# A change to a kernel

A Trainium2 kernel in Tile. Each change is traced through the code before it is run; then its result is given, and at the end why.

## The inputs

From the reference program:

~~~python
D_MODEL = 1024
BATCH = 1
SEQ = 128
DEPTH = 2
DEC_BATCH = 1
DEC_SEQ = 1024
PAST_LEN = 128
GRID_W = 64
RWKV_HEAD = 64
N_RWKV = 4
D_RWKV = N_RWKV * RWKV_HEAD
LORA_W = 64
LORA_A = 64
GN_EPS = 64e-5
MLA_HEADS = 8
MLA_NOPE = 64
MLA_ROPE = 32
MLA_V = 64
D_MLA = MLA_HEADS * MLA_V
Q_RANK = 256
KV_RANK = 128
ROPE_BASE = 10000.0
ROPE_PAIRS_AXIS = MLA_ROPE // 4
SOFTMAX_SCALE = (MLA_NOPE + MLA_ROPE) ** -0.5
Q_BLOCK = 128
LRU_BLOCKS = 4
LRU_BLOCK = 64
D_LRU = LRU_BLOCKS * LRU_BLOCK
CONV_W = 4
CONV_LEFT = 2
LRU_C = 8.0
IN_SIZES = (D_RWKV, D_RWKV, D_RWKV, D_RWKV, Q_RANK, KV_RANK, MLA_ROPE, D_MLA, D_LRU, D_LRU)
D_IN = sum(IN_SIZES)
D_MIX = D_RWKV + D_MLA + D_LRU
ALPHA = (2 * DEPTH) ** 0.25
OUT_INIT = (8 * DEPTH) ** -0.25
LN_EPS = 1e-5
kernel_name = "hybrid_rwkv7_mla_rglru_diffusion_step"
~~~

The reference program's inputs, by name, type and shape:

~~~text
x_prompt: float32 [1, 128, 1024]
x_sample: float32 [1, 1024, 1024]
state_rwkv: float32 [1, 2, 2, 4, 64, 64]
cache_mla_ckv: float32 [1, 2, 128, 128]
cache_mla_krope: float32 [1, 2, 128, 32]
state_lru: float32 [1, 2, 2, 256]
c: float32 [1, 1024]
c_ctx: float32 [1024]
w_mod: float32 [2, 1024, 3072]
b_mod: float32 [2, 3072]
w_in: float32 [2, 1024, 2464]
rw_w0: float32 [2, 2, 256]
rw_w1: float32 [2, 2, 1024, 64]
rw_w2: float32 [2, 2, 64, 256]
rw_a0: float32 [2, 2, 256]
rw_a1: float32 [2, 2, 1024, 64]
rw_a2: float32 [2, 2, 64, 256]
rw_kk: float32 [2, 256]
rw_ka: float32 [2, 256]
rw_rk: float32 [2, 4, 64]
rw_lnx_g: float32 [2, 256]
rw_lnx_b: float32 [2, 256]
mla_qnorm: float32 [2, 256]
mla_wuq: float32 [2, 256, 768]
mla_kvnorm: float32 [2, 128]
mla_wukv: float32 [2, 128, 1024]
lru_conv_w: float32 [2, 4, 256]
lru_conv_b: float32 [2, 256]
lru_wa: float32 [2, 2, 4, 64, 64]
lru_ba: float32 [2, 2, 256]
lru_wx: float32 [2, 2, 4, 64, 64]
lru_bx: float32 [2, 2, 256]
lru_lambda: float32 [2, 2, 256]
w_out: float32 [2, 1024, 1024]
ln_g: float32 [2, 1024]
ln_b: float32 [2, 1024]
~~~

## The kernel

This version passes the check below. Parts that the changes do not touch are left out, as marked.

~~~python
import math
from contextlib import ExitStack
import numpy as np
import concourse.bass as bass
import concourse.tile as tile
from concourse import bass_utils, mybir
from concourse._compat import with_exitstack
F32 = mybir.dt.float32
F32R = mybir.dt.float32r
AF = mybir.ActivationFunctionType
ALU = mybir.AluOpType
AX = mybir.AxisListType
ADD, SUB, MUL, POW, MAX = ALU.add, ALU.subtract, ALU.mult, ALU.pow, ALU.max
L = 2
D = 1024
NS = 1024
NP = 128
NT = NS + NP
NTILE = NT // 128
KT = D // 128
# ... lines 21 to 23 left out
H = 8
# ... lines 25 to 28 left out
SM_SCALE = 96 ** -0.5
LWS = -0.5 * math.exp(-0.5)
NKS = 128 + NS
CQ_AT = 4
ORDER = (2,3,8,0,1,4,5,6,7)
PROMPT_AT = ((0, 0), (9, 4))
XW = 1154
V_BM, V_W0, V_A0, V_KK, V_KA, V_RK, V_QN, V_KVN = 0, 24, 28, 32, 34, 36, 38, 40
# ... lines 37 to 42 stand in the diff
                  wukv_in, lruw_in, wout_in, st_in, ckvc_in, krc_in,
                  x_out, st_out, ckv_out, kr_out, lru_out, dbg=None, layers=L):
    nc = tc.nc
    dbg = dbg or {}
    PS = bass.MemoryType.PSUM
    cp = ctx.enter_context(tc.tile_pool(name="cp", bufs=1))
# ... lines 49 to 56 stand in the diff
        return sb.tile(shape, dt, name=f"{tag}_{uid[0]}", tag=tag, bufs=bufs or BUFS[tag])
    def shaped(v, shape):
        names = "abcdefg"[:len(shape) - 1]
        if len(names) == 1:
            return v
        return v.rearrange(f"p ({' '.join(names)}) -> p {' '.join(names)}", **dict(zip(names[:-1], shape[1:-1])))
    def W(tag, shape, dt=F32):
        n = int(np.prod(shape[1:]))
        return shaped(T(tag, [128, WORDS.get(tag, 512)], dt)[: shape[0], :n], shape)
    def cut(t, at, shape):
        return shaped(t[: shape[0], at:at + int(np.prod(shape[1:]))], shape)
    PB = {"a": 2, "b": 2, "pv": 1, "cx": 1, "rw": 2}
    def P(tag="a"):
        uid[0] += 1
        return pp.tile([128, 512], F32, name=f"ps_{tag}_{uid[0]}", tag=tag, bufs=PB[tag])
    dma = nc.sync.dma_start
    mm = nc.tensor.matmul
    act = nc.scalar.activation
    vtt, vts, vstt = nc.vector.tensor_tensor, nc.vector.tensor_scalar, nc.vector.scalar_tensor_tensor
    gtt = nc.gpsimd.tensor_tensor
    def tap(name, ap, idx=None):
        if name in dbg:
            dma(dbg[name] if idx is None else dbg[name][idx], ap)
# ... lines 80 to 92 left out
    two = cp.tile([128, 64], F32, name="two")
    nc.vector.memset(two, 2.0)
    def rsqrt(out, in_, n, eps, tag="sm"):
        t = T(tag, [128, 16])
        nc.vector.tensor_scalar(t[:, :n], in_, float(eps), None, op0=ADD)
        gtt(out, t[:, :n], nhalf.to_broadcast([128, n]), op=POW)
# ... lines 99 to 102 left out
    ct = T("sm", [128, 16])
    act(ct, cT.rearrange("p a b -> p (a b)"), AF.Tanh, scale=0.5)
    vstt(ct, ct, 1.0, cT.rearrange("p a b -> p (a b)"), ADD, MUL)
    nc.vector.tensor_scalar(cS[:, :, 0:2], ct.rearrange("p (a b) -> p b a", a=2), 0.5, None, op0=MUL)
    def dram(shape, name, bufs=1):
        uid[0] += 1
        return dr.tile(shape, F32, name=f"{name}_{uid[0]}", tag=name, bufs=bufs)
    x1_d = dram([NT, D], "x1_d")
    def mm3(ps, pairs):
        n = len(pairs)
        for i_, (ah, al, bh, bl) in enumerate(pairs):
            mm(ps, lhsT=ah, rhs=bh, start=i_ == 0, stop=False)
            mm(ps, lhsT=ah, rhs=bl, start=False, stop=False)
            mm(ps, lhsT=al, rhs=bh, start=False, stop=i_ == n - 1)
    def load_split(dst_h, dst_l, src):
        n = src.shape[2]
        for o in range(0, n, 128):
            m = min(128, n - o)
            for k in range(0, KT, 4):
                raw = W("kp", [128, 4, m])
                dma(raw, src[:, k:k + 4, o:o + m])
                nc.scalar.copy(dst_h[:, k:k + 4, o:o + m], raw)
                vtt(dst_l[:, k:k + 4, o:o + m], raw, dst_h[:, k:k + 4, o:o + m], op=SUB)
    def adaln_begin(l):
        vec = sb.tile([128, NV], F32, name=f"vec{l}", tag="vec", bufs=2)
        dma(vec, vec_in[l])
        modT = sb.tile([128, 16, 2], F32, name=f"modT{l}", tag="modT", bufs=2)
        return vec, modT, dram([2, D], "grow_d", 2)
    def adaln(l, ada, n0, n1, tag, half_=None, pt=None):
        vec, modT, gate_row = ada
        cw = 256 if tag == "t" else 128
        kw = KT if tag == "t" else 4
        for n in range(n0, n1):
            for o in range(0, 256, cw) if half_ is None else [128 * half_]:
                wm = [W(tag, [128, kw, cw]) for _ in range(KT // kw)]
                for i, w in enumerate(wm):
                    dma(w, wmod_in[l, n, :, kw * i:kw * i + kw, o:o + cw])
                ps = P(pt or "a")
# ... lines 141 to 147 stand in the diff
                if n < 8:
                    m0 = 2 * n + o // 128
                    for j in range(nj):
                        mm(pm[:, 2 * j:2 * j + 2], lhsT=row[:, 128 * j:128 * j + 128], rhs=sel, start=True, stop=True)
                    vtt(modT[:, m0:m0 + nj, :], pm[:, 0:2 * nj].rearrange("p (j s) -> p j s", s=2),
# ... lines 153 to 159 stand in the diff
            nc.vector.tensor_scalar(modT[:, 8:16, :], modT[:, 8:16, :], 1.0, None, op0=ADD)
    def first_weights(l):
        wh, wl = W("t", [128, KT, 288], F32R), W("t", [128, KT, 288], F32R)
        load_split(wh, wl, wtk_in[l, :, :, 0:288])
        return wh, wl
    ada = adaln_begin(0)
    adaln(0, ada, 0, 8, "t")
    w1 = first_weights(0)
    for l in range(layers):
# ... lines 169 to 172 left out
        hv = sb.tile([128, 24], F32, name=f"hv{l}", tag="hv", bufs=2)
# ... lines 174 to 178 left out
        nc.vector.tensor_scalar(omk, kah, -1.0, 1.0, op0=MUL, op1=ADD)
        sp = sb.tile([128, 24], F32, name=f"sp{l}", tag="sp", bufs=2)
        lam = vec[:, V_LAM:V_LAM + 4]
        y_, z_, z2, p_, m4sp = (sp[:, 4 * i:4 * i + 4] for i in range(5))
        nc.vector.tensor_scalar(p_, lam, -1.0, None, op0=MUL)
        vtt(y_, lam, p_, op=ALU.min)
        act(y_, y_, AF.Exp)
        nc.vector.tensor_scalar(z_, y_, 2.0, None, op0=ADD)
        nc.vector.reciprocal(z_, z_)
        vtt(z_, z_, y_, op=MUL)
        vtt(z2, z_, z_, op=MUL)
        nc.vector.memset(m4sp, 1.0 / 17.0)
        for n_ in (15, 13, 11, 9, 7, 5, 3, 1):
            vtt(m4sp, m4sp, z2, op=MUL)
            nc.vector.tensor_scalar(m4sp, m4sp, 1.0 / n_, None, op0=ADD)
        vtt(m4sp, m4sp, z_, op=MUL)
        nc.vector.tensor_scalar(p_, p_, 0.0, -4.0, op0=MAX, op1=MUL)
        vstt(m4sp, m4sp, -8.0, p_, MUL, ADD)
        Ub = {}
        xs_ = {}
        def load_x(i):
            xs_[i] = [W("rw2", [128, 512]) for _ in range(2)]
            for j in range(2):
                dma(xs_[i][j], (x_in if l == 0 else x1_d)[128 * i:128 * i + 128, 512 * j:512 * j + 512])
        def make_u(i):
            b, bt = divmod(i, 3)
            if b not in Ub:
                Ub[b] = W("t", [128, KT, BLK], F32R), W("t", [128, KT, BLK], F32R)
            s = 0 if i < NS // 128 else 1
            st = T("sm", [128, 16])
            xh = xs_[i]
            for j in range(2):
                nc.vector.bn_stats(st[:, 6 * j:6 * j + 6], xh[j])
            mv = T("sm", [128, 16])
            nc.vector.bn_aggr(mv[:, 0:2], st[:, 0:12].rearrange("p (a b) -> p a b", a=2))
            rsqrt(mv[:, 2:3], mv[:, 1:2], 1, LN_EPS)
            cs = slice(128 * bt, 128 * bt + 128)
# ... lines 216 to 246 left out
        def u_tile(i):
            h_, l_ = Ub[i // 3]
            cs = slice(128 * (i % 3), 128 * (i % 3) + 128)
# ... lines 250 to 254 left out
        for n_, i in enumerate(ORDER):
# ... lines 256 to 318 left out
        for i in range(NTILE):
# ... lines 320 to 340 left out
            for j in range(2):
                h_, l_ = (t_[:, 128 * bt:128 * bt + 128] for t_ in cqs[b % 2][j])
# ... lines 343 to 365 left out
        def lru_piece(f, p):
# ... lines 367 to 371 left out
            st = lru[f]
# ... lines 373 to 375 left out
            for e in range(2):
# ... lines 377 to 381 left out
                tr, a_, q_ = W("rw2", [128, n]), W("rw2", [128, n]), W("rw2", [128, n])
# ... lines 383 to 413 left out
        ada_todo = [(l, ada, n, h_) for n in range(8, 12) for h_ in range(2)] if l == 0 else []
# ... lines 415 to 422 left out
        for n_, t in enumerate(order):
# ... lines 424 to 429 left out
            for j in range(NBLK):
                ps = P("a")
                bs = slice(BLK * j, BLK * j + BLK)
                cs = slice(6 * j, 6 * j + 6)
# ... lines 434 to 466 left out
            if t == FT_R + 1:
# ... lines 468 to 472 left out
                inv = T("smr", [128, 36])
# ... lines 474 to 481 left out
                for f in range(2):
                    for jj in range(NBLK):
                        ib = W("rw2", [128, 3, 128])
                        for eo in range(2):
                            src = inv_d[3 * jj:3 * jj + 3, f, eo, :]
# ... lines 487 to 494 left out
            ada_todo = ada_todo[1:] if n_ >= 0 else ada_todo
# ... lines 496 to 511 left out
        kt = [shaped(t_[:, 0:2 * NKS].bitcast(F32R), [128, 2, NKS]) for t_ in ktT]
        def val(i):
            return V0[:, i, :] if i < 6 else V1[:, 512 * (i - 6):512 * (i - 5)] if i < 9 else Vp
        for i in range(10):
            ps = P("a")
            ks = slice(128 * i, 128 * i + 128)
            mm3(ps, [(ckvh[:, ks], ckvl[:, ks], wv[0], wv[1])])
            nc.scalar.copy(val(i), ps)
        ktp = [t_[:, 2 * NKS:2 * NKS + 512].bitcast(F32R) for t_ in ktT]
# ... lines 521 to 523 left out
        for n_, (k_, n) in enumerate(ktz):
# ... lines 525 to 529 left out
        for o, n, src in ((0, 128, krc_in[l]), (128, 512, krT_d[:, 128:640]), (640, 512, krT_d[:, 640:1152]), (NKS, 128, krT_d[:, NKS:NKS + 128])):
            raw = W("pe", [128, 512])
            dma(raw[64:96, :n], src)
            for b in range(2):
                if o < NKS:
                    dh, dl, rr = kt[b][64:96, 0, o:o + n], kt[b][64:96, 1, o:o + n], raw[64:96, :n]
                else:
                    dh, dl = (k_[64:96, 256 * b:256 * b + 256].rearrange("p (h t) -> p h t", h=2) for k_ in ktp)
                    rr = raw[64:96, None, :n].to_broadcast([32, 2, n])
                nc.scalar.copy(dh, rr)
                vtt(dl, rr, dh, op=SUB)
        w2 = sb.tile([128, 2, 256], F32, name=f"w2_{l}", tag="w2", bufs=1)
        dma(w2, w2_in[l])
        lnx = sb.tile([128, 2, 2, 64], F32, name=f"lnx{l}", tag="lnx", bufs=1)
        for eo in range(2):
# ... lines 545 to 547 left out
        sets = [T("t", [128, 3072]) for _ in range(3)]
        s3, s4, s5 = (T("t", [128, 3072]) for _ in range(3))
        wsets = []
        for i in range(3):
            wsets.append(dict(
                ezr=cut(sets[i], 0, [128, 2, 2, 2, 2, 2, 64]),
                bkt=cut(sets[i], 2048, [128, 2, 2, 2, 2, 64]),
                abr=cut(s3, 1024 * i, [128, 2, 2, 2, 64]),
                tt=cut(s3, 1024 * i + 512, [128, 2, 2, 2, 64])))
# ... lines 557 to 559 left out
        svs = [cut(s5, 256 + 512 * i, [128, 2, 2, 2, 64]) for i in range(2)]
        U8 = [128, 2, 4, 64]
        Of, Bd, BdT, HT = cut(s5, 1280, U8), cut(V1, 1536, U8), cut(V1, 2048, U8), cut(V1, 2560, U8)
# ... lines 563 to 567 left out
        fl3 = lambda t: t.rearrange("p a b c -> p (a b c)")
        flat = lambda t: t.rearrange("p a b -> p (a b)")
        def prep_window(w, fc, bc):
            w.update(fc=fc, bc=bc)
            ezr, bkt, abr = w["ezr"], w["bkt"], w["abr"]
            abz = w["abz"] = W("abz", [128, 2, 2, 2, 64])
# ... lines 574 to 577 left out
            S8 = [128, 2, 2, 2, 64]
            tw, ta = W("rw2", S8), W("rw2", S8)
            for d in range(2):
                pl = P("rw")
                plv = pl.rearrange("p (a s f t) -> p a s f t", a=2, s=2, f=2)
                rows = slice(64 * d, 64 * d + 64)
# ... lines 584 to 592 stand in the diff
            f8 = lambda t: t.rearrange("p d s f t -> p (d s f) t")
            lw_, Lc = tw, W("rw2", S8)
            nc.vector.tensor_scalar(fl(lw_), fl(tw), LWS, LWS, op0=MUL, op1=ADD)
            nc.vector.tensor_tensor_scan(f2(Lc)[:, 0], rst, f2(lw_)[:, 0], 0.0, op0=MUL, op1=ADD)
            nc.vector.tensor_tensor_scan(f2(Lc)[:, 1, ::-1], rst, f2(lw_)[:, 1, ::-1], 0.0, op0=MUL, op1=ADD)
            eLx, eL, eLm = W("rw2", S8), lw_, Lc
            gtt(fl(eLx), fl(Lc), fl(lw_), op=SUB)
            act(fl(eLx), fl(eLx), AF.Exp)
            act(fl(eL), fl(Lc), AF.Exp)
            act(fl(eLm), fl(Lc), AF.Exp, scale=-1.0)
            wc = w["wc"] = T("wc", [128, 2, 2, 2], bufs=4)
# ... lines 604 to 606 left out
            kx = W("rw2", S8)
            for f in range(2):
                act(f4(kx)[:, :, f, :], f4(ta)[:, :, f, :], AF.Identity, scale=kah[:, f:f + 1], bias=omk[:, f:f + 1])
            vtt(f4(kx), f4(kx), k4, op=MUL)
            t1 = ta
            vstt(t1.rearrange("p d s f t -> p (d s) (f t)"), t1.rearrange("p d s f t -> p (d s) (f t)"), 1.0,
                 nkk4.rearrange("p a f t -> p a (f t)"), ADD, MUL)
            bk8 = bk.rearrange("p d s f o t -> p (d s f) o t")
            vstt(bk8[:, :, 1, :], f8(t1), -0.5, f8(eLm), MUL, MUL)
            for eo in range(2):
                R_ = slice(64 * eo, 64 * eo + 64)
                ez = ezr[R_, eo].rearrange("p d s f z t -> p (d s) f z t")
                vtt(ez[:, :, :, 0, :], nkk4[R_], f4(eLx)[R_], op=MUL)
                gtt(ez[:, :, :, 1, :], r4[R_], f4(eL)[R_], op=MUL)
                vtt(bk8[R_, :, 2 - 2 * eo, :], f8(kx)[R_], f8(eLm)[R_], op=MUL)
            bkf = bk.rearrange("p d s f o t -> p d s f (o t)")
            for s in range(2):
                for eo in range(2):
                    pa = P("rw")
                    R_ = slice(64 * eo, 64 * eo + 64)
                    K_ = slice(64 * (1 - eo), 64 * (1 - eo) + 64)
                    o = 64 * (1 - eo)
                    pav = pa.rearrange("p (d f c) -> p d f c", d=2, f=2)
                    for d in range(2):
# ... lines 631 to 636 stand in the diff
                    nc.scalar.copy(abz[R_, :, s], pav[R_, :, :, 0:64])
                    nc.scalar.copy(abr[R_, :, s], pav[R_, :, :, 64:128])
            for d in range(2):
                v_ = abr[:, d].rearrange("p s f t -> p (s f) t")
                gtt(v_, v_, mask[:, d, None, 64:128].to_broadcast([128, 4, 64]), op=MUL)
            for eo in range(2):
                pb = P("rw")
                pbv = pb.rearrange("p (d s f k) -> p d s f k", d=2, s=2, f=2)
                R_ = slice(64 * eo, 64 * eo + 64)
                o = 64 * (1 - eo)
                for d in range(2):
# ... lines 648 to 653 stand in the diff
            for d in range(2):
                for eo in range(2):
                    R_ = slice(64 * eo, 64 * eo + 64)
                    dst = N_d[d, 0, eo, 0:64, :]
                    dma(bass.AP(tensor=dst.tensor, offset=dst.offset, ap=[[64, 64], [2 * 4160, 4], [1, 64]]),
                        abz[R_, d].rearrange("p s f t -> p (s f) t"))
                    gtt(Of[R_, d].rearrange("p a (b c) -> p a b c", b=4), abz[R_, d].rearrange("p s f (b c) -> p (s f) b c", b=4),
                        omask[R_, d, None, :, None].to_broadcast([64, 4, 4, 16]), op=MUL)
            for d in range(2):
                src = N_d[d, 0, 0, 0:1, 0:1]
                dma(U_[96 * d:96 * d + 32], bass.AP(tensor=src.tensor, offset=src.offset, ap=[[1040, 32], [64, 16], [1, 16]]))
# ... lines 665 to 667 left out
            for t in range(15, 0, -1):
# ... lines 669 to 671 left out
                vtt(X[0:64, 0:t, t:16], X[0:64, 0:t, t:16], tv, op=ADD)
            nc.scalar.copy(XO[0:32], X[0:32])
            nc.vector.tensor_copy(flat(XO)[32:64], flat(X)[32:64, ::-1])
            nc.scalar.copy(XO[64:96], X[0:32].rearrange("p a b -> p b a"))
            nc.vector.tensor_copy(XO[96:128], X[32:64, ::-1, ::-1].rearrange("p a b -> p b a"))
            X_d = dram([2, 2, 4, 2, 64, 16], "X_d", 2)
            dma(X_d.rearrange("o d a e i j -> (o d a e i j)").rearrange("(p x) -> p x", p=128), flat(XO))
            for o in (1, 0):
                for eo in range(2):
                    dma(Bdc[64 * eo:64 * eo + 64, o], X_d[o, :, :, eo].rearrange("d a i j -> i (d a) j"))
# ... lines 682 to 687 stand in the diff
                for d in range(2):
                    for a in range(4):
                        for eo in range(2):
# ... lines 691 to 701 stand in the diff
            for d, c in ((0, w["fc"][s]), (1, w["bc"][s])):
                for eo in range(2):
                    dma(sv[half_(1 - eo), eo, d], v_d[64 * c:64 * c + 64, eo])
        def set_state(st, ST):
            sv = st[2]
            nc.scalar.copy(sv[0:64, 0], ST[0:64])
            nc.scalar.copy(sv[64:128, 1], ST[64:128])
# ... lines 709 to 715 stand in the diff
            v4 = lambda t: t.rearrange("p (d f v) -> p d f v", d=2, f=2)
            pR, pY = v4(pX[:, 0:256]), v4(pX[:, 256:512])
            if s:
                pR, pY = pY, pR
            pS, pN = pR, pY
# ... lines 721 to 755 stand in the diff
            dma(y, yr_d[0, c0:c0 + n].rearrange("c p f -> p c f"))
            dma(y1, yr_d[1, c0:c0 + n].rearrange("c p f -> p c f"))
            vtt(y, y, y1, op=ADD)
            st = T("gst", [128, 8, 6], bufs=1)
            mv = T("gmv", [128, 8, 2], bufs=1)
            rs = T("smr", [128, 16])
            yv = y.rearrange("p c (f v) -> p (c f) v", f=2)
            for i_ in range(g):
                nc.vector.bn_stats(st[:, i_], yv[:, i_])
            for i_ in range(g):
                nc.vector.bn_aggr(mv[:, i_], st[:, i_:i_ + 1])
            rsqrt(rs[:, 0:g], mv[:, 0:g, 1], g, GN_EPS, "smr")
            for i_ in range(g):
                vts(yv[:, i_], yv[:, i_], mv[:, i_, 0:1], rs[:, i_:i_ + 1], op0=SUB, op1=MUL)
            y4 = y.rearrange("p c (f v) -> p c f v", f=2)
            vtt(y4, y4, lnx[:, 0, None].to_broadcast([128, n, 2, 64]), op=MUL)
            gtt(y4, y4, lnx[:, 1, None].to_broadcast([128, n, 2, 64]), op=ADD)
            vt = W("rw2", [128, n, 128])
            for eo in range(2):
                dma(vt[64 * eo:64 * eo + 64], v_d[64 * c0:64 * (c0 + n), eo].rearrange("(c t) f v -> t c (f v)", t=64))
# ... lines 776 to 786 stand in the diff
                    R_ = slice(64 * eo, 64 * eo + 64)
                    vtt(gt[R_], ptv[0:64, 0:n, eo], gt[R_], op=MUL)
                dma(yT_d[c0 // 2:(c0 + n) // 2, :, f, :].rearrange("i p t -> p i t"),
                    gt.rearrange("p c t -> p (c t)").rearrange("p (i t) -> p i t", t=128))
        wins = [((16, 17), (17, 16))] + [((2 * i, 2 * i + 1), (15 - 2 * i, 14 - 2 * i)) for i in range(8)]
        STp = new_state()
# ... lines 793 to 830 stand in the diff
            b = h % 2
            hs = slice(64 * h, 64 * h + 64)
# ... lines 833 to 838 stand in the diff
        def prompt_keys(g):
            ps = P("a")
# ... lines 841 to 846 stand in the diff
        for pair in qs_:
            for t_ in pair:
                nc.gpsimd.memset(t_[96:128].bitcast(F32), 0.0)
        def prep_unit(u):
            h, q0 = u["h"], u["q0"]
            qh, qo = qs_[u["i"] % 3]
            ql = qo[0:96].bitcast(F32)
            for d_, r0, n in ((qn_d, 0, 64), (qr_d, 64, 32)):
                if q0 < NS:
                    dma(ql[r0:r0 + n], d_[n * h:n * h + n, q0:q0 + 512])
                else:
                    dma(ql[r0:r0 + n].rearrange("p (h t) -> p h t", h=4), d_[n * h:n * (h + 4), q0:].rearrange("(h p) t -> p h t", h=4))
            nc.scalar.copy(qh[0:96], ql)
            gtt(qo[0:96], ql, qh[0:96], op=SUB)
            mx = T("sm", [128, 16])
            m1 = T("sm", [128, 16])
            if q0 < NS:
                for qt in range(4):
                    qc = qh[0:96, 128 * qt:128 * qt + 128]
# ... lines 866 to 871 stand in the diff
                    nc.vector.tensor_copy(mx[:, qt:qt + 1], sc[:, 511:512])
                ps = P("b")
# ... lines 874 to 879 stand in the diff
                ps = P("b")
# ... lines 881 to 935 stand in the diff
                for e in range(2):
# ... lines 937 to 943 stand in the diff
                    i0 = (q0 + 256 * e) // 128
                    dma(yT_d[i0:i0 + 2, r0:r0 + 64, 2 + h // 2, :].rearrange("i p t -> p i t"),
                        gm[64 * e:64 * e + 64].rearrange("p (i t) -> p i t", t=128))
            else:
                dma(yT_d[NTILE - 1, :, 2 + h // 2:4 + h // 2, :], gm.rearrange("p (f t) -> p f t", f=2))
        us = [dict(h=h, q0=q0) for h in range(H) for q0 in (0, 512)]
        for at, h in PROMPT_AT:
# ... lines 951 to 975 stand in the diff
                    tt_ = W("pe", [128, 4, 128])
                    dma(tt_, yT_d[i, :, 4 * j:4 * j + 4])
                    dma(dbg["yT"][l, i, :, 4 * j:4 * j + 4], tt_)
        wo_h = [W("t", [128, 3, D], F32R) for _ in range(3)]
        wo_l = [W("t", [128, 3, D], F32R) for _ in range(3)]
        for k in range(KT):
            for j in range(2):
                raw = W("kp", [128, 512])
                js = slice(512 * j, 512 * j + 512)
                dma(raw, wout_in[l, 128 * k:128 * k + 128, js])
                nc.scalar.copy(wo_h[k // 3][:, k % 3, js], raw)
# ... lines 987 to 992 left out
        for s in range(2):
            dma(gb[:, s], gate_row[s:s + 1].to_broadcast([128, D]))
            gtt(gb[:, s], gb[:, s], lgb[:, 2], op=ADD)
        if l + 1 < layers:
            w1 = first_weights(l + 1)
        for i in ORDER:
            s = 0 if i < NS // 128 else 1
            yh, yl = [], []
            for j in range(2):
                yr = W("pe", [128, 4, 128])
                dma(yr, yT_d[i, :, 4 * j:4 * j + 4])
                h_, l_ = W("q", [128, 4, 128], F32R), W("kp", [128, 4, 128], F32R)
                nc.scalar.copy(h_, yr)
                gtt(l_, yr, h_, op=SUB)
                yh.append(h_)
                yl.append(l_)
            st = T("sm", [128, 16])
            zt = []
            for j in range(2):
                js = slice(512 * j, 512 * j + 512)
                xt = W("rw2", [128, 512])
                dma(xt, (x_in if l == 0 else x1_d)[128 * i:128 * i + 128, js])
                ps = P("a")
                mm3(ps, [(yh[k // 4][:, k % 4], yl[k // 4][:, k % 4], wo_h[k // 3][:, k % 3, js], wo_l[k // 3][:, k % 3, js]) for k in range(KT)])
                z = W("rw2", [128, 512])
                vtt(z, ps, gb[:, s, js], op=MUL)
                vstt(z, xt, ALPHA, z, MUL, ADD)
                nc.vector.bn_stats(st[:, 6 * j:6 * j + 6], z)
                zt.append(z)
            mv = T("sm", [128, 16])
            nc.vector.bn_aggr(mv[:, 0:2], st[:, 0:12].rearrange("p (a b) -> p a b", a=2))
            rsqrt(mv[:, 2:3], mv[:, 1:2], 1, LN_EPS)
            for j in range(2):
                js = slice(512 * j, 512 * j + 512)
# ... lines 1027 to 1031 left out
def _consts():
# ... lines 1033 to 1046 left out
    inv = (np.float32(10000.0) ** (-np.arange(8, dtype=np.float32) / np.float32(8))).astype(np.float32)
    row = np.repeat(np.arange(NS // 64), 64).astype(np.float32)
# ... lines 1049 to 1059 left out
def _layout(x_prompt, x_sample, state_rwkv, cache_mla_ckv, cache_mla_krope, state_lru, c, c_ctx,
# ... lines 1061 to 1063 left out
    A = np.asarray
    C = np.ascontiguousarray
# ... lines 1066 to 1075 left out
    kp = lambda w: w.reshape(w.shape[:-2] + (KT, 128, w.shape[-1])).swapaxes(-3, -2)
# ... lines 1077 to 1097 left out
    st = A(state_rwkv)[0].reshape(L, 2, 2, 2, 64, 64)
    st = C(st.transpose(0, 3, 5, 1, 2, 4).reshape(L, 128, 2, 2, 64))
# ... lines 1100 to 1110 left out
_OUTS = [(NT, D), (L, 128, 2, 2, 64), (L, 128, 128), (L, 128, 32), (L, 128, 4)]
def kernel(**inputs):
# ... lines 1113 to 1115 left out
    for name, a in zip(_NAMES, _layout(**inputs)):
        arrays[f"in_{name}_dram"] = a
        args.append(nc.dram_tensor(f"in_{name}_dram", a.shape, mybir.dt.from_np(a.dtype), kind="ExternalInput").ap())
    for i, shape in enumerate(_OUTS):
        args.append(nc.dram_tensor(f"out_{i}_dram", shape, F32, kind="ExternalOutput").ap())
# ... lines 1121 to 1123 left out
    x, st, ckv, kr, lru = (np.asarray(r.results[0][f"out_{i}_dram"]) for i in range(len(_OUTS)))
    st = st.reshape(L, 2, 64, 2, 2, 64).transpose(0, 3, 4, 1, 5, 2).reshape(1, L, 2, 4, 64, 64)
    lru = lru.reshape(L, 128, 2, 2).transpose(0, 2, 3, 1).reshape(1, L, 2, 256)
    return (x[NS:][None], x[:NS][None], np.ascontiguousarray(st), ckv[None], kr[None], np.ascontiguousarray(lru))
~~~

## The check

Each version is built for the chip and then run in the instruction-level simulator with its race detector on. The run must end, and the outputs must be finite and agree with the reference within bounds. A version can fail by a data race, a semaphore race, a deadlock, NaN or inf, wrong values, a read of memory that it has not written, or a refusal by the build. The simulator fills memory that was never written with NaN and refuses most reads of bytes that still belong to an earlier tile. Tile gives a tile its slot at its first write; tiles of one tag take their slots in the order in which the code first writes them, while other ready work may be reordered; a deadlock over slots is found when the kernel is built. The race detector takes semaphore waits and drains, with what follows from them, as order. Queue order serves between TensorE's matmuls and transposes, except in the row-tile case below; on another engine it does not order a compute instruction's write after an earlier compute instruction's read, whatever the distance. It also counts as data races, when nothing orders them, two engines on one PSUM bank and 32-partition quadrant, reads included; two matmuls from different row tiles of one tiling mode into one bank and quadrant; and two Pool instructions in which different Q7 cores both read or both write the same 16 partitions, the cores being counted from each operand's start partition. A wait on an engine's compute instruction covers its earlier compute instructions. Most reads of SBUF or PSUM bytes last written under another tensor's name are refused, padding included.

## Change 1, to the kernel above

~~~diff
--- before.py
+++ after.py
@@ -37,6 +37,28 @@
 V_CW, V_CB, V_BA, V_BX, V_LAM, V_H0, NV = 41, 49, 51, 55, 59, 63, 67
 C_ID, C_MASK, C_RST, C_SEL, C_HALF, C_KCOS, C_KSIN, C_OM, C_BM, NC_ = 0, 128, 384, 640, 642, 644, 788, 932, 940, 944
 FT_LW, FT_LA, FT_K, FT_R, FT_G, FT_XL, FT_GL, FT_GM, NFT = 0, 1, 2, 4, 6, 8, 10, 12, 16
+LAT_PREP, LAT_INV, LAT_C1, LAT_C2, LAT_C3, LAT_MAX = 14.0, 22.0, 1.0, 0.9, 1.8, 1.5
+def interleave(streams):
+    now, ready = 0.0, {i: 0.0 for i in range(len(streams))}
+    while ready:
+        blocked = set()
+        while ready:
+            can = [i for i in ready if i not in blocked]
+            go = [i for i in can if ready[i] <= now]
+            if not go:
+                now = min(ready[i] for i in can)
+                continue
+            try:
+                r = next(streams[go[0]])
+            except StopIteration:
+                del ready[go[0]]
+                continue
+            if r is None:
+                blocked.add(go[0])
+                continue
+            now += r[0]
+            ready[go[0]] = now + r[1]
+            break
 @with_exitstack
 def hybrid_kernel(ctx: ExitStack, tc: tile.TileContext, x_in, cT_in, kc_in, rope_in, vec_in,
                   bgate_in, lnx_in, lngb_in, kvrow_in, wmod_in, wft_in, wtk_in, w2_in, wuq_in,
@@ -49,8 +71,8 @@
     sb = ctx.enter_context(tc.tile_pool(name="sb", bufs=1))
     dr = ctx.enter_context(tc.tile_pool(name="dr", bufs=1, space=bass.MemoryType.DRAM))
     pp = ctx.enter_context(tc.tile_pool(name="pp", bufs=1, space=PS))
-    BUFS = {"t": 10, "rw2": 8, "q": 6, "pe": 4, "ls": 2, "ep": 2, "kp": 5, "mxb": 1, "sm": 6, "smr": 2, "abz": 2}
-    WORDS = {"t": 3072, "rw2": 516, "ep": 256}
+    BUFS = {"t": 10, "rw2": 8, "q": 6, "pe": 4, "ls": 2, "ep": 2, "kp": 5, "mxb": 1, "ar": 2, "sm": 6, "smr": 2, "abz": 2}
+    WORDS = {"t": 3072, "rw2": 516, "ep": 256, "ar": 128}
     uid = [0]
     def T(tag, shape, dt=F32, bufs=None):
         uid[0] += 1
@@ -141,7 +163,7 @@
                 for k in range(KT):
                     g = k % 4
                     mm(ps[32 * g:32 * g + 32, :cw], lhsT=cS[:, k, :], rhs=wm[k // kw][:, k % kw, :], start=k < 4, stop=k >= 4)
-                row = W("ep", [128, cw])
+                row = W("ep" if tag == "t" else "ar", [128, cw])
                 nc.vector.tensor_copy(row, ps[:, :cw])
                 pm = P(pt or "rw")
                 nj = cw // 128
@@ -153,7 +175,7 @@
                         vec[:, V_BM + m0:V_BM + m0 + nj, None].to_broadcast([128, nj, 2]), op=ADD)
                 else:
                     mm(pm[0:2, :cw], lhsT=sel, rhs=row, start=True, stop=True)
-                    gr = W("ep", [128, cw])
+                    gr = W("ep" if tag == "t" else "ar", [128, cw])
                     nc.vector.tensor_copy(gr[0:2], pm[0:2, :cw])
                     dma(gate_row[:, 256 * (n - 8) + o:256 * (n - 8) + o + cw], gr[0:2])
         if n1 == 8 and half_ != 0:
@@ -584,9 +606,11 @@
                 for a in range(2):
                     for f in range(2):
                         mm(plv[:, a, :, f, :], lhsT=w2[rows, a, 128 * f:128 * f + 128], rhs=hid[rows, :, a, :], start=True, stop=True)
+                yield 0.86, 0.0
                 for f in range(2):
                     act(tw[:, d, :, f, :], plv[:, 0, :, f, :], AF.Tanh, bias=hv[:, 2 * d + f:2 * d + f + 1], scale=0.5)
                     act(ta[:, d, :, f, :], plv[:, 1, :, f, :], AF.Tanh, bias=hv[:, 4 + 2 * d + f:5 + 2 * d + f], scale=0.5)
+            yield 0.0, LAT_PREP
             fl = lambda t: t.rearrange("p d s f t -> p (d s f t)")
             f2 = lambda t: t.rearrange("p d s f t -> p d (s f t)")
             f4 = lambda t: t.rearrange("p d s f t -> p (d s) f t")
@@ -631,6 +655,7 @@
                         for f in range(2):
                             mm(pav[:, d, f, :], lhsT=bkf[R_, d, s, f, o:o + 128], rhs=ezr[R_, eo, d, s, f].rearrange("p z t -> p (z t)"),
                                start=True, stop=True)
+                    yield 0.86, 0.6
                     for d in range(2):
                         vtt(ezr[K_, eo, d, s].rearrange("p f z t -> p f (z t)"), pav[K_, d],
                             mask[K_, d, None, :].to_broadcast([64, 2, 128]), op=MUL)
@@ -648,6 +673,7 @@
                     for s in range(2):
                         for f in range(2):
                             nc.tensor.transpose(pbv[:, d, s, f, :], bkf[R_, d, s, f, o:o + 128], ident[R_, R_])
+                yield 0.86, 0.5
                 nc.scalar.copy(bkt[:, eo], pbv)
         def invert(w):
             abz, tt = w["abz"], w["tt"]
@@ -682,6 +708,7 @@
             for o, t_, ttt in ((1, BdT, vtt), (0, Bd, gtt)):
                 ttt(t_.rearrange("p d a (b j) -> p (d a) b j", b=4), Bdc[:, o, :, None, :].to_broadcast([128, 8, 4, 16]),
                     bmask[:, None, :, None].to_broadcast([128, 8, 4, 16]), op=MUL)
+            yield 0.0, LAT_INV
             def product(lhsT, rhs):
                 ps = P("rw")
                 pv_ = ps.rearrange("p (d a t) -> p d a t", d=2, a=4)
@@ -691,11 +718,14 @@
                             R_ = slice(64 * eo, 64 * eo + 64)
                             mm(pv_[R_, d, a], lhsT=lhsT[R_, d, a], rhs=rhs[R_, d, a], start=True, stop=True)
                 return pv_
-            nc.scalar.copy(HT, product(Of, BdT))
+            p_ = product(Of, BdT)
+            yield 1.7, 1.1
+            nc.scalar.copy(HT, p_)
             Y1, Y2 = Of, BdT
-            vtt(fl3(Y1), fl3(product(HT, Bd)), fl3(Bd), op=ADD)
-            vtt(fl3(Y2), fl3(product(HT, Y1)), fl3(Bd), op=ADD)
-            vtt(tt.rearrange("p d s f t -> p (d s f t)"), fl3(product(HT, Y2)), fl3(Bd), op=ADD)
+            for src, dst in ((Bd, fl3(Y1)), (Y1, fl3(Y2)), (Y2, tt.rearrange("p d s f t -> p (d s f t)"))):
+                p_ = product(HT, src)
+                yield 1.7, 1.1
+                vtt(dst, fl3(p_), fl3(Bd), op=ADD)
         half_ = lambda eo: slice(64 * eo, 64 * eo + 64)
         def load_v(st):
             w, s, sv = st
@@ -709,7 +739,7 @@
         def new_state():
             return T("st", [128, 2, 2, 64], bufs=3)
         pX = P("cx")
-        def chain(st, ST, nxt):
+        def chain(st, ST, nxt, out):
             w, s, sv = st
             ezr, bkt, abr, tt = w["ezr"], w["bkt"], w["abr"], w["tt"]
             units = [(d, f) for d in range(2) for f in range(2)]
@@ -721,35 +751,38 @@
             for d, f in units:
                 for eo in range(2):
                     mm(pR[half_(eo), d, f, :], lhsT=ezr[:, eo, d, s, f, 0, :], rhs=sv[:, eo, d, f, :], start=True, stop=True)
-            rs = T("rs", [128, 2, 2, 64], bufs=1)
-            nc.vector.tensor_copy(rs, pR)
             for d, f in units:
                 for eo in range(2):
                     mm(pY[half_(eo), d, f, :], lhsT=ezr[:, eo, d, s, f, 1, :], rhs=sv[:, eo, d, f, :], start=True, stop=True)
+            yield 1.7, LAT_C1
+            rs = T("rs", [128, 2, 2, 64], bufs=1)
+            nc.vector.tensor_copy(rs, pR)
             ys = T("ys", [128, 2, 2, 64], bufs=2)
             nc.scalar.copy(ys, pY)
             for d, f in units:
                 for eo in range(2):
                     h_ = half_(eo)
                     mm(pS[h_, d, f, :], lhsT=tt[h_, d, s, f, :], rhs=rs[h_, d, f, :], start=True, stop=True)
+            yield 0.86, LAT_C2
             nc.vector.tensor_copy(sv[0:64, 0], pS[0:64])
             nc.scalar.copy(sv[64:128, 1], pS[64:128])
             for d, f in units:
                 for eo in range(2):
                     mm(pN[half_(eo), d, f, :], lhsT=bkt[:, eo, d, s, f, :], rhs=sv[:, eo, d, f, :], start=True, stop=True)
+            for d, f in units:
+                for eo in range(2):
+                    h_ = half_(eo)
+                    mm(pR[h_, d, f, :], lhsT=abr[h_, d, s, f, :], rhs=sv[h_, eo, d, f, :], start=True, stop=True)
+            yield 1.7, LAT_C3
             SN = new_state()
             vtt(SN, pN, ST, op=ADD)
             vtt(SN, SN, w["wc"][:, :, s, :, None].to_broadcast([128, 2, 2, 64]), op=MUL)
             if nxt is not None:
                 set_state(nxt, SN)
-            for d, f in units:
-                for eo in range(2):
-                    h_ = half_(eo)
-                    mm(pR[h_, d, f, :], lhsT=abr[h_, d, s, f, :], rhs=sv[h_, eo, d, f, :], start=True, stop=True)
             vtt(ys, pR, ys, op=ADD)
             for d, c in ((0, w["fc"][s]), (1, w["bc"][s])):
                 dma(yr_d[d, c], ys[:, d].rearrange("p f v -> p (f v)"))
-            return SN
+            out.append(SN)
         def group_norm(c0, n):
             g = 2 * n
             y, y1 = W("rw2", [128, n, 128]), W("rw2", [128, n, 128])
@@ -776,11 +809,13 @@
             vt8 = vt.rearrange("p c (f v) -> p (c f) v", f=2)
             gtt(vt8, vt8, bon[:, c0:c0 + n].rearrange("p c f -> p (c f)")[:, :, None].to_broadcast([128, g, 64]), op=MUL)
             vtt(yv, yv, vt8, op=ADD)
+            yield 0.0, 16.0
             for f in range(2):
                 pt = P("rw")
                 ptv = pt.rearrange("p (c e t) -> p c e t", c=4, e=2)
                 for c in range(n):
                     nc.tensor.transpose(pt[0:64, 128 * c:128 * c + 128], y4[:, c, f], ident)
+                yield 0.45, 1.0
                 gt = W("rw2", [128, n, 64])
                 dma(gt.rearrange("p c t -> p (c t)"), gate_d[f, :, 64 * c0:64 * (c0 + n)])
                 for eo in range(2):
@@ -793,38 +828,47 @@
         nc.vector.memset(STp, 0.0)
         STs = new_state()
         dma(STs, st_in[l])
-        def prep(i):
-            prep_window(wsets[i % 3], *wins[i])
-        prep(0)
-        steps = {0: (wsets[0], 0, svs[0])}
-        load_v(steps[0])
-        set_state(steps[0], STp)
-        invert(wsets[0])
-        prep(1)
-        for i in range(9):
-            for s in range(2):
-                q = 2 * i + s
+        done = dict(prep=0, inv=0, chain=0, unit=0, mprep=0)
+        def prep_stream():
+            for i in range(9):
+                while done["chain"] < i - 2:
+                    yield None
+                yield from prep_window(wsets[i % 3], *wins[i])
+                done["prep"] += 1
+        def invert_stream():
+            for i in range(9):
+                while done["prep"] <= i:
+                    yield None
+                yield from invert(wsets[i % 3])
+                done["inv"] += 1
+        def chain_stream():
+            out = [STp]
+            st = None
+            for q in range(18):
+                i, s = divmod(q, 2)
+                while done["inv"] <= i or done["prep"] <= min(i + 1, 8):
+                    yield None
+                if st is None:
+                    st = (wsets[0], 0, svs[0])
+                    load_v(st)
+                    set_state(st, STp)
                 nxt = None
                 if q < 17:
-                    nxt = steps[q + 1] = (wsets[(q + 1) // 2 % 3], (q + 1) % 2, svs[(q + 1) % 2])
+                    nxt = (wsets[(q + 1) // 2 % 3], (q + 1) % 2, svs[(q + 1) % 2])
                     load_v(nxt)
-                if i == 0:
-                    STp = chain(steps[q], STp, nxt if s == 0 else None)
-                    if s == 1:
-                        dma(st_out[l], STp)
-                        set_state(nxt, STs)
-                else:
-                    STs = chain(steps[q], STs, nxt)
-            if i + 2 < 9:
-                prep(i + 2)
-            if i + 1 < 9:
-                invert(wsets[(i + 1) % 3])
-            if i == 6:
-                group_norm(16, 2)
-                group_norm(4, 4)
-                group_norm(8, 4)
-        group_norm(0, 4)
-        group_norm(12, 4)
+                yield from chain(st, out[-1], None if q == 1 else nxt, out)
+                if q == 1:
+                    dma(st_out[l], out[-1])
+                    set_state(nxt, STs)
+                    out.append(STs)
+                st = nxt
+                if s == 1:
+                    done["chain"] += 1
+        def norm_stream():
+            for c0, n, w in ((16, 2, 1), (4, 4, 7), (8, 4, 7), (0, 4, 9), (12, 4, 9)):
+                while done["chain"] < w:
+                    yield None
+                yield from group_norm(c0, n)
         if dbg.get("stop") == "rwkv":
             continue
         def keys(h):
@@ -833,6 +877,7 @@
             for o in range(0, NKS, 384):
                 ps = P("a")
                 mm3(ps[0:64, :384], [(wk_h[:, hs], wk_l[:, hs], ckvh[:, o:o + 384], ckvl[:, o:o + 384])])
+                yield 0.49, 0.3
                 dh, dl = (kt[b][0:64, e, o:o + 384] for e in range(2))
                 nc.scalar.copy(dh, ps[0:64, :384])
                 vtt(dl, ps[0:64, :384], dh, op=SUB)
@@ -841,6 +886,7 @@
             for j in range(4):
                 hs = slice(64 * (4 * g + j), 64 * (4 * g + j) + 64)
                 mm3(ps[0:64, 128 * j:128 * j + 128], [(wk_h[:, hs], wk_l[:, hs], ckvh[:, NKS:], ckvl[:, NKS:])])
+            yield 1.3, 1.6
             nc.scalar.copy(ktp[0][0:64], ps[0:64])
             vtt(ktp[1][0:64], ps[0:64], ktp[0][0:64], op=SUB)
         qs_ = [(W("q", [128, 512], F32R), W("q", [128, 512], F32R)) for _ in range(3)]
@@ -866,6 +912,7 @@
                     p0, p1 = P("b"), P("b")
                     mm(p1, lhsT=qc, rhs=kt[h % 2][0:96, 0, 512:1024], start=True, stop=True)
                     mm(p0, lhsT=qc, rhs=kt[h % 2][0:96, 0, 0:512], start=True, stop=True)
+                    yield 0.43, LAT_MAX
                     sc = W("mxb", [128, 512])
                     nc.scalar.copy(sc, p1)
                     nc.vector.tensor_tensor_scan(sc, p0, sc, -3e38, op0=MAX, op1=MAX)
@@ -874,6 +921,7 @@
                 for qt in range(4):
                     cs = slice(128 * qt, 128 * qt + 128)
                     mm(ps[:, cs], lhsT=qh[0:96, cs], rhs=kt[h % 2][0:96, 0, 1024:NKS], start=True, stop=True)
+                yield 0.43, 1.2
                 nc.vector.tensor_reduce(mx[:, 4:8], ps.rearrange("p (a b) -> p a b", a=4), axis=AX.X, op=MAX)
                 vtt(m1[:, 0:4], mx[:, 0:4], mx[:, 4:8], op=MAX)
             else:
@@ -881,55 +929,64 @@
                 for qt in range(4):
                     cs = slice(128 * qt, 128 * qt + 128)
                     mm(ps[:, cs], lhsT=qh[0:96, cs], rhs=ktp[0][0:96, cs], start=True, stop=True)
+                yield 0.43, 1.0
                 nc.vector.tensor_reduce(m1[:, 0:4], ps.rearrange("p (a b) -> p a b", a=4), axis=AX.X, op=MAX)
             nqt = 4
             pt = P("b")
             nc.tensor.transpose(pt[0:nqt, 0:128], m1[:, 0:nqt], ident)
+            yield 0.1, 0.5
             mr = T("mr", [128, 128], F32R, bufs=2)
             nc.scalar.mul(mr[0:nqt], pt[0:nqt, 0:128], -1.0)
             for qt in range(nqt):
                 dma(qh[96:97, 128 * qt:128 * qt + 128].bitcast(F32), mr[qt:qt + 1].bitcast(F32))
             u["qh"], u["qo"] = qh, qo
-        def attend(u):
+        def scores(u, j):
             h, q0, qh, qo = (u[n] for n in ("h", "q0", "qh", "qo"))
             smp = q0 < NS
-            nkt = NKS // 128 if smp else 1
-            if smp:
-                parts = [(256 * e, 64 * e, 0, 256) for e in range(2)]
+            ks = slice(128 * j, 128 * j + 128)
+            ps = P("a")
+            for cs in [slice(0, 512)] if smp else [slice(128 * q_, 128 * q_ + 128) for q_ in range(4)]:
+                kh, kl = (kt[h % 2][:, e, ks] if smp else ktp[e][:, cs] for e in range(2))
+                mm3(ps[:, cs], [(kh, kl, qh[:, cs], qo[:, cs])])
+            yield 0.65, 0.0
+            pe = u["pe", j] = W("pe", [128, 512])
+            act(pe, ps, AF.Exp, scale=SM_SCALE)
+        def weigh(u, j):
+            h, smp = u["h"], u["q0"] < NS
+            if j == 0:
+                u["parts"] = [(256 * e, 64 * e, 0, 256) for e in range(2)] if smp else \
+                    [(128 * j_, 64 * (j_ % 2), 128 * (j_ // 2), 128) for j_ in range(4)]
+                u["pv"] = P("pv")
+            pv, pe = u["pv"], u["pe", j]
+            for t0, r, c, n in u["parts"]:
+                hh = h if smp else h + t0 // 128
+                mm(pv[r:r + 64, c:c + n], lhsT=val(j if smp else 9)[:, 64 * hh:64 * hh + 64], rhs=pe[:, t0:t0 + n],
+                   start=j == 0, stop=j == u["n"] - 1)
+            yield 0.48, 0.0
+            if j == 0:
+                u["ls"] = pe
             else:
-                parts = [(128 * j, 64 * (j % 2), 128 * (j // 2), 128) for j in range(4)]
-            pv = P("pv")
-            ls = None
-            for j in range(nkt):
-                ks = slice(128 * j, 128 * j + 128)
-                ps = P("a")
-                for cs in [slice(0, 512)] if smp else [slice(128 * q_, 128 * q_ + 128) for q_ in range(4)]:
-                    kh, kl = (kt[h % 2][:, e, ks] if smp else ktp[e][:, cs] for e in range(2))
-                    mm3(ps[:, cs], [(kh, kl, qh[:, cs], qo[:, cs])])
-                pe = W("pe", [128, 512])
-                act(pe, ps, AF.Exp, scale=SM_SCALE)
-                for t0, r, c, n in parts:
-                    hh = h if smp else h + t0 // 128
-                    mm(pv[r:r + 64, c:c + n], lhsT=val(j if smp else 9)[:, 64 * hh:64 * hh + 64], rhs=pe[:, t0:t0 + n],
-                       start=j == 0, stop=j == nkt - 1)
-                if ls is None:
-                    ls = pe
-                else:
-                    sum_ = W("ls", [128, 512]) if j == 1 else ls
-                    gtt(sum_, ls, pe, op=ADD)
-                    ls = sum_
-            o_ = W("ep", [128, 256])
-            nc.scalar.copy(o_, pv[:, 0:256])
+                sum_ = W("ls", [128, 512]) if j == 1 else u["ls"]
+                gtt(sum_, u["ls"], pe, op=ADD)
+                u["ls"] = sum_
+            if j == u["n"] - 1:
+                u["o"] = W("ep", [128, 256])
+                nc.scalar.copy(u["o"], pv[:, 0:256])
+        def finish(u):
+            h, q0 = u["h"], u["q0"]
+            smp = q0 < NS
             pl = P("b")
             for qt in range(4):
-                mm(pl[:, qt:qt + 1], lhsT=ls[:, 128 * qt:128 * qt + 128], rhs=two[:, 0:1], start=True, stop=True)
+                mm(pl[:, qt:qt + 1], lhsT=u["ls"][:, 128 * qt:128 * qt + 128], rhs=two[:, 0:1], start=True, stop=True)
+            yield 0.86, 1.0
             rl = T("sm", [128, 16])
             nc.vector.reciprocal(rl[:, 0:4], pl[:, 0:4])
             pr = P("b")
-            for t0, r, c, n in parts:
+            for t0, r, c, n in u["parts"]:
                 for o in range(0, n, 128):
                     qt = (t0 + o) // 128
                     mm(pr[r:r + 64, c + o:c + o + 128], lhsT=rl[:, qt:qt + 1].to_broadcast([128, 64]), rhs=ident, start=True, stop=True)
+            yield 0.53, 0.0
             gm = W("ep", [128, 256])
             r0 = 64 * (h % 2)
             if smp:
@@ -937,7 +994,7 @@
                     dma(gm[64 * e:64 * e + 64], gate_d[4 + h // 2, r0:r0 + 64, q0 + 256 * e:q0 + 256 * e + 256])
             else:
                 dma(gm.rearrange("p (f t) -> p f t", f=2), gate_d[4 + h // 2:6 + h // 2, :, NS:].rearrange("f p t -> p f t"))
-            gtt(gm, gm, o_, op=MUL)
+            gtt(gm, gm, u["o"], op=MUL)
             vtt(gm, pr[:, 0:256], gm, op=MUL)
             if smp:
                 for e in range(2):
@@ -951,25 +1008,44 @@
             us.insert(at, dict(h=h, q0=NS))
         for i, u in enumerate(us):
             u["i"] = i
-        def prepare(i):
-            u = us[i]
-            if u["q0"] == 0:
-                keys(u["h"])
-            elif u["q0"] == NS:
-                prompt_keys(u["h"] // 4)
-            prep_unit(u)
-        prepare(0)
-        prepare(1)
-        for i, u in enumerate(us):
-            if i + 2 < len(us):
-                prepare(i + 2)
-            k_ = len(ada_todo) // (len(us) - i) + (len(ada_todo) % (len(us) - i) > 0)
-            todo, ada_todo = ada_todo[:k_], ada_todo[k_:]
-            for l_, a_, n, h_ in todo[:1]:
-                adaln(l_, a_, n, n + 1, "kp", h_, "pv")
-            attend(u)
-            for l_, a_, n, h_ in todo[1:]:
-                adaln(l_, a_, n, n + 1, "kp", h_, "pv")
+            u["n"] = NKS // 128 if u["q0"] < NS else 1
+        def mprep_stream():
+            for i, u in enumerate(us):
+                while done["unit"] < i - 2:
+                    yield None
+                if u["q0"] == 0:
+                    yield from keys(u["h"])
+                elif u["q0"] == NS:
+                    yield from prompt_keys(u["h"] // 4)
+                yield from prep_unit(u)
+                done["mprep"] += 1
+        def attend_stream(todo):
+            tiles = [(u, j) for u in us for j in range(u["n"])]
+            late = []
+            for n_ in range(len(tiles) + 2):
+                if n_ < len(tiles):
+                    u, j = tiles[n_]
+                    while done["mprep"] <= u["i"]:
+                        yield None
+                    yield from scores(u, j)
+                for g in [g for at_, g in late if at_ == n_]:
+                    yield from g
+                if n_ >= 2:
+                    u, j = tiles[n_ - 2]
+                    yield from weigh(u, j)
+                    if j == u["n"] - 1:
+                        done["unit"] += 1
+                        late.append((min(n_ + 3, len(tiles) + 1), finish(u)) if n_ < len(tiles) + 1 else (n_, finish(u)))
+                        k_ = -(-len(todo) // (len(us) - u["i"]))
+                        for l_, a_, n, h_ in todo[:k_]:
+                            adaln(l_, a_, n, n + 1, "kp", h_, "pv")
+                            yield 1.5, 0.0
+                        todo = todo[k_:]
+            for at_, g in late:
+                yield from g
+        streams = [chain_stream(), invert_stream(), prep_stream(), norm_stream(), mprep_stream(), attend_stream(ada_todo)]
+        with tc.manual_schedule(engines={nc.tensor.engine}):
+            interleave(streams)
         if "yT" in dbg:
             for i in range(NTILE):
                 for j in range(2):
~~~

### Trace

**Step 1. The hunks in order.**
- h1: `LAT_*` constants and `interleave`, a round-robin over generators with a modelled clock.
- h2: tag `ar`, 2 bufs of 128 words.
- h3, h4: `adaln` `row` and `gr` move from `ep` to `ar` when `tag != "t"`.
- h5 to h7: yields in `prep_window`, with PSUM tag `rw` (2 banks).
- h8, h9: yields in `invert`; its product loop is rewritten.
- h10 to h12: `chain` yields, `rs` is read after the pY matmuls, and the `abr` matmuls move before `SN`. Bank `pX` (tag `cx`).
- h13: `group_norm` yields, with `rw` and `rw2`.
- h14: the window loop becomes four streams gated by `done`.
- h15, h16: yields in `keys` and `prompt_keys` (tag `a`).
- h17 to h19: yields in `prep_unit`; `attend` is split into `scores`, `weigh` and `finish`, with tags `a`, `pv`, `b`, `pe`, `ls`, `ep`, `sm`.
- h20: `mprep_stream`, `attend_stream`, and `tc.manual_schedule` on the tensor engine.

**Step 2. `interleave`: can it spin or drop a stream?** A stream that yields `None` goes into `blocked`, and any real yield breaks out and clears `blocked`. If every stream blocked, `min` over an empty `can` would raise. First trip: chain blocks (`inv` 0), invert blocks (`prep` 0), and prep runs its first window, since `done["chain"] < -2` is false. Norm blocks and mprep runs. A middle trip: prep at i=3 needs `chain` 1, chain i=0 needs `prep` 2 and `inv` 1, both reachable. Chain i=8 needs `prep` 9, and prep i=8 needs `chain` 6. The gates form no cycle.

**Step 3. New operands in `ar`.** On the "kp" path `cw` is 128, so `row` and `gr` are [128,128], which fits 128 words. `row` is written whole by `tensor_copy(row, ps[:, :cw])` before its matmul. `gr[0:2]` is written before the DMA reads `gr[0:2]`. Growth is 2 × 512 B per partition. These closes are by the printed lines.

**Step 4. `chain`'s reordered use of `pR`.** The `abr` product now writes `pR`, which with s=0 is the left half of `pX`, while `SN` reads `pN = pY`, the other half. `pS` is `pR` too; its readers `sv[0:64, 0]` and `sv[64:128, 1]` precede the new matmuls in the code. It is one tile, and Tile tracks accesses in code order, so WAR and same-bank pairs of two engines get waits. The values are unchanged: `abr` and `sv` are the same operands, and `sv` here is the current step's buffer while `set_state(nxt, SN)` writes the other `svs` entry. No fault.

**Step 5. Slots of `rw` across streams.** With prep, invert and norm each able to pause holding one bank, three tiles can be wanted for two slots. Does the third wait on a later TensorE instruction? Each paused bank is drained by ACT or DVE (`act(tw…)`, `nc.scalar.copy(HT, p_)`, `vtt(gt[R_], …)`), needing only TensorE work already issued. The waiting matmul then proceeds. No cycle is visible here; the left-out lines of `prep_window` cannot be counted for `rw2`.

**Step 6. Order of units and tiles.** `PROMPT_AT = ((0, 0), (9, 4))`. Insertion at 0 and then at 9 gives unit 0 prompt, units 1 to 8 the samples of h0 to h3, unit 9 prompt, units 10 to 17 the samples of h4 to h7. `u["n"]` is 1152/128 = 9 for a sample and 1 for a prompt. Tiles: unit 0 is tile 0, unit 1 is 1 to 9, unit 8 is 64 to 72, unit 9 is tile 73, unit 10 is 74 to 82.

**Step 7. Slots of `pe` (4).** Around unit 9: at n_=77 `scores` wants a buffer for tile 77. Held are tile 73 (the prompt's `ls`, until its `finish`), tile 74 (`ls`, until `gtt(sum_, u["ls"], pe)` at j=1, also in n_=77 but later), 75 and 76. That is four, so the exp of 77 waits for the add of `weigh` tile 75. That `weigh` matmul needs pe 75, already written, and bank `pv`. The exp itself holds only one bank of `a`. So `pe` alone would merely stall. Whether `weigh` can be reached depends on `finish`, which is issued just before it.

**Step 8. Slots of `ep` (2).** `weigh` allocates `u["o"] = W("ep", [128, 256])` at a unit's last tile, and `finish` later allocates `gm = W("ep", [128, 256])`, three trips on: `late.append((min(n_ + 3, len(tiles) + 1), finish(u)) …`. Can two `o` tiles be alive when a `gm` is first written?
- Unit 0: `o` written at n_=2, `finish` at n_=5. Unit 1's `o` comes at n_=11. One `o` plus one `gm`, which fits.
- Units 1 to 2: `o` at n_=11, `finish` at 14, next `o` at 20. It fits.
- Unit 8: last tile 72, weighed at n_=74, so `o(8)` takes an `ep` slot and `finish(8)` is due at 77.
- Unit 9: tile 73, weighed at n_=75, so `o(9)` takes the second slot and `finish(9)` is due at 78.
- n_=77: `finish(8)` runs and its `gm` DMA is the third first write of `ep`.

The only reader of `o(8)` is `gtt(gm, gm, u["o"], op=MUL)`, which needs that `gm`. The only reader of `o(9)` is the same line in `finish(9)`, whose `gm(9)` is first written after `gm(8)`. `BUFS` gives `"ep": 2`, and `W` passes no other count.

**Step 9. Is there any escape?** First writes of a tag go in code order: `o(8)`, `o(9)`, `gm(8)`, `gm(9)`. `o(9)` cannot fall behind `gm(8)`, because `weigh` at n_=75 is emitted two trips before `finish` at 77. A release waits for all accessors, so `o(8)` is not freed before the multiply. `adaln` no longer uses `ep` here, so it neither helps nor hurts. The old `attend` wrote `o_` and `gm` of one unit together, at most two alive. The cycle is therefore `gm(8)` on a slot, the slot on `o(8)` or `o(9)`, and those on `gm(8)` or `gm(9)`.

**Step 10. Remaining places.** `ls` holds at most two: unit 8's until n_=77, and unit 10's taken at n_=77 after `finish(8)`. `pv` has one bank, drained into `o` before the next `P("pv")`. In `b`, `prep_unit` takes `p0, p1` with p1 written first; both are drained by ACT and DVE without later TensorE work. `u["parts"]` and `u["o"]` are set in `weigh` before `finish` reads them.

**Step 11. Weighing.** The `ep` cycle does not depend on timing: it follows from tile counts and code order alone, in layer 0 at units 8 and 9, and nothing else found is a certain fault. It would be met while the schedule is built, before any simulated value. Forecast: the build should report a slot deadlock on `ep`.

Verdict before the run: it deadlocks (chance of passing: 4 in 100).

### Result

The version deadlocked.

~~~text
DeadlockException: Deadlock detected!
Tile ep_1468_9313 (needed by I-9314, InstDMACopy from kernel.py::994) is waiting for a slot of tag 'ep' of pool 'sb' (bufs=2); all of that tag's slots are held by ep_1413_9066, ep_1436_9179.
Tile kp_1568_9711 (needed by I-9713, InstDMACopy from kernel.py::161) is waiting for a slot of tag 'kp' of pool 'sb' (bufs=5); all of that tag's slots are held by kp_1518_9529, kp_1519_9530, kp_1567_9710, kp_681_3985, kp_682_3986.
Tile ps_b_1487_9385 (needed by I-9386, InstMatmult from kernel.py::913) is waiting for a slot of tag 'b' of pool 'pp' (bufs=2); all of that tag's slots are held by ps_b_1466_9302, ps_b_1482_9363.
If the tiles on a line above must be live at the same time, raise bufs= for their tag or give some of them another tag.
  line 1197, in kernel: with tile.TileContext(nc, schedule_with_timeline_sim=True) as tc:
~~~

## Trying a fix

Steps 8 and 9 found this. ep_1468_9313 is gm(8), and ep_1413_9066 and ep_1436_9179 are o(8) and o(9), filling bufs=2; the kp and b lines likely follow. finish(8) must precede weigh's o(9), which needs no extra SBUF.

~~~diff
--- before.py
+++ after.py
@@ -1036,5 +1036,5 @@
                     if j == u["n"] - 1:
                         done["unit"] += 1
-                        late.append((min(n_ + 3, len(tiles) + 1), finish(u)) if n_ < len(tiles) + 1 else (n_, finish(u)))
+                        late.append((min(n_ + 3, n_ + us[u["i"] + 1]["n"], len(tiles) + 1), finish(u)) if n_ < len(tiles) + 1 else (n_, finish(u)))
                         k_ = -(-len(todo) // (len(us) - u["i"]))
                         for l_, a_, n, h_ in todo[:k_]:
~~~

finish(8) moves from trip 77 to 75, ahead of weigh of tile 73, so the first writes become o(8), gm(8), o(9), gm(9). gm(8) finds a free slot, and o(9) waits only for releases that need earlier TensorE work. Other units keep three trips, and only the last unit, in the else branch, has no successor. No space is added. The main risk is a second slot cycle or race that this deadlock hid, perhaps over rw2 in left-out lines. Chance of passing: 80 in 100.

The patched version passed the check.

The run confirms that the build finds a slot order and that the check passes; the patched version was not run on a chip. The patch cures the fault and gives up two trips of delay for `finish(8)`. "must precede" is too strong: the message also names another cure, to give some of the tiles another tag. "Other units keep three trips" is false of the last unit: its `(n_, finish(u))` is appended in the last trip, after that trip's test of `at_ == n_`, so the closing `for at_, g in late:` runs it right after the trips, before the patch as after it.

## Why change 1 failed

The rule comes from the check's text and the code: a tag's slots are given at first write, in code order, and each is freed only after its tile's last use. Before the change, `attend` wrote `o_` and `gm` of one unit with no other unit's `ep` tile between them, so two slots were enough even around a one-tile prompt unit.

On a chip. The build stops while the instructions are being ordered, so no program exists and nothing reaches a chip.

The trace in hindsight. The forecast before the first run was right. Step 8 decided it, counting trips 74, 75, 77 and 78 over two slots, and step 9 closed the escape through first-write order; both hold.

Step 1 is wrong in two details: `interleave` is not a round-robin, since it always runs `go[0]`, the first ready stream in list order, and its hunk labels slip by one from h12, which is the `group_norm` hunk, to h16, which is the first `prep_unit` hunk.

Step 5 left `rw2` open because lines of `prep_window` are omitted; the message names no `rw2` or `rw` wait, and the patched version passed. Step 10 treated `b` only for `prep_unit` and did not mention `pr` of `finish`, which likely holds one of the two `b` slots in the message as a consequence. The trace named no second fault, and the passing run showed none.

To carry over. When a software pipeline delays the consumer of a tile by a fixed number of trips, count the live tiles of its tag around the shortest unit: a one-tile unit can take its slot before the previous unit's consumer gets its own.
